# A change to a kernel

A Trainium2 kernel in raw Bass. Each change is traced through the code before it is run; then its result is given, and at the end why.

## The inputs

From the reference program:

~~~python
D_MODEL = 2048
BATCH = 1
SEQ = 256
DEPTH = 1
GRID_W = 64
CTX_LEN = 256
RET_HEADS = 4
RET_DK = 256
RET_DV = 256
GLA_HEADS = 4
GLA_DK = 128
GLA_DV = 256
GLA_LOW_RANK = 16
GLA_GATE_NORM = 16.0
CHUNK = 64
D_FF = ((8 * D_MODEL // 3 + 255) // 256) * 256
ROPE_BASE = 10000.0
EPS = 1e-6
RET_QK = RET_HEADS * RET_DK
RET_VW = RET_HEADS * RET_DV
GLA_KW = GLA_HEADS * GLA_DK
GLA_VW = GLA_HEADS * GLA_DV
SPLIT_SIZES = (RET_QK, RET_VW, GLA_KW, GLA_VW, 2 * GLA_LOW_RANK,
               RET_QK, RET_VW, GLA_KW, GLA_VW, D_MODEL, D_MODEL)
N_CTX_COLS = RET_QK + RET_VW + GLA_KW + GLA_VW + 2 * GLA_LOW_RANK
D_IN = sum(SPLIT_SIZES)
kernel_name = 'hybrid_retention_gla_block'
_drawn_inputs = setup_inputs
def setup_inputs(seed: int = 0) -> dict:
    key = jax.random.key(seed)
    ks = jax.random.split(key, 24)
    f32 = jnp.float32
    def nrm(k, shape, scale):
        return jax.random.normal(k, shape, f32) * scale
    ret_init = np.log(-np.log(1.0 - np.exp(np.linspace(np.log(1.0 / 32), np.log(1.0 / 512), RET_HEADS))))
    ret_decay = jnp.asarray(ret_init, f32)[None, None, :] + nrm(ks[10], (DEPTH, 2, RET_HEADS), 0.05)
    return {
        'x': nrm(ks[0], (BATCH, SEQ, D_MODEL), 1.0),
        'c': nrm(ks[1], (BATCH, D_MODEL), 1.0),
        'ctx': nrm(ks[2], (BATCH, CTX_LEN, D_MODEL), 1.0),
        'c_ctx': nrm(ks[3], (D_MODEL,), 1.0),
        'w_mod': nrm(ks[4], (DEPTH, D_MODEL, 6 * D_MODEL), 0.5 * D_MODEL ** -0.5),
        'b_mod': nrm(ks[5], (DEPTH, 6 * D_MODEL), 0.01),
        'norm_mix_pre': 1.0 + nrm(ks[6], (DEPTH, D_MODEL), 0.05),
        'norm_mix_post': 1.0 + nrm(ks[7], (DEPTH, D_MODEL), 0.05),
        'norm_ffn_pre': 1.0 + nrm(ks[8], (DEPTH, D_MODEL), 0.05),
        'norm_ffn_post': 1.0 + nrm(ks[9], (DEPTH, D_MODEL), 0.05),
        'w_in': nrm(ks[11], (DEPTH, D_MODEL, D_IN), D_MODEL ** -0.5),
        'ret_decay': ret_decay,
        'gla_a_up': nrm(ks[12], (DEPTH, 2, GLA_LOW_RANK, GLA_KW), GLA_LOW_RANK ** -0.5),
        'gla_a_bias': nrm(ks[13], (DEPTH, 2, GLA_KW), 0.01),
        'ret_gn': 1.0 + nrm(ks[14], (DEPTH, RET_VW), 0.05),
        'gla_gn': 1.0 + nrm(ks[15], (DEPTH, GLA_VW), 0.05),
        'w_up_ret': nrm(ks[16], (DEPTH, RET_VW, D_MODEL), RET_VW ** -0.5),
        'w_up_gla': nrm(ks[17], (DEPTH, GLA_VW, D_MODEL), GLA_VW ** -0.5),
        'w_out': nrm(ks[18], (DEPTH, D_MODEL, D_MODEL), D_MODEL ** -0.5),
        'ffn_w_gate': nrm(ks[19], (DEPTH, D_MODEL, D_FF), D_MODEL ** -0.5),
        'ffn_w_up': nrm(ks[20], (DEPTH, D_MODEL, D_FF), D_MODEL ** -0.5),
        'ffn_w_down': nrm(ks[21], (DEPTH, D_FF, D_MODEL), D_FF ** -0.5),
    }
def setup_inputs(seed=0):
    import zlib
    import numpy as np
    out = dict(_drawn_inputs(seed))
    spreads = {}
    factors = {'b_mod': 3.098,
     'norm_mix_post': 3.506,
     'norm_ffn_pre': 2.85,
     'norm_ffn_post': 3.806,
     'gla_a_bias': 8.0,
     'ret_gn': 5.467,
     'gla_gn': 5.275}
    for name, (base, spread) in spreads.items():
        noise = np.random.default_rng([zlib.crc32(name.encode()), seed]).standard_normal(out[name].shape)
        drawn = base * np.exp(spread * noise) if base else spread * noise
        out[name] = __import__('jax').numpy.asarray(drawn.astype(out[name].dtype))
    for name, factor in factors.items():
        out[name] = (out[name] * factor).astype(out[name].dtype)
    return out
~~~

## The kernel

This version passes the check below. Parts that the changes do not touch are left out, as marked.

~~~python
import math
from contextlib import ExitStack
import numpy as np
import concourse.bass as bass
from concourse import mybir
F32 = mybir.dt.float32
F32R = mybir.dt.float32r
U8 = mybir.dt.uint8
ALU = mybir.AluOpType
ACT = mybir.ActivationFunctionType
AX_X = mybir.AxisListType.X
P = 128
D = 2048
KT = D // P
L = 256
MT = L // P
N = 512
RH, RDK = 4, 256
GH, GDK, GDV = 4, 128, 256
LOW = 16
D_FF = ((8 * D // 3 + 255) // 256) * 256
C_RK, C_RV, C_GK, C_GV, C_GA = 0, 1024, 2048, 2560, 3584
C_RQ, C_RG, C_GQ, C_GG, C_GATE_A = 3616, 4640, 5664, 6176, 7200
D_IN = 11296
EPS = 1e-6
GATE_NORM = 16.0
CTX_BLOCKS = C_GA // N
LAT_BLOCKS = (D_IN - C_RQ) // N
FF_BLOCKS = D_FF // N
OUT_BLOCKS = D // N
RAW, SPLIT = 8, 4
MOD_BLOCKS = 8
QUARTERS = 4
LEVELS = [1, 2, 4, 8, 16, 32, 64, 128]
# ... lines 35 to 43 left out
    before = (s < np.arange(L + 1)[None, :]).astype(f).reshape(MT, P, L + 1).transpose(1, 0, 2)
    after = (s > np.arange(L)[None, :]).astype(f).reshape(MT, P, L).transpose(1, 0, 2)
# ... lines 46 to 56 left out
def build(nc, x, c, ctx_in, c_ctx, w_mod, b_mod, norm_mix_pre, norm_mix_post, norm_ffn_pre, norm_ffn_post,
# ... lines 58 to 60 left out
    px = nc.dram_tensor("px", (L, D_IN), F32, kind="Internal").ap()
    pc = nc.dram_tensor("pc", (L, C_GA), F32, kind="Internal").ap()
    kwd = nc.dram_tensor("kwd", (2, L, GH * GDK), F32, kind="Internal").ap()
    gwd = nc.dram_tensor("gwd", (2, D), F32, kind="Internal").ap()
    hsd = nc.dram_tensor("hsd", (L, D), F32, kind="Internal").ap()
    with ExitStack() as ctx:
        cursor = [(nc.sbuf_base + 31) // 32 * 32]
        def at(name, shape, dt, offset):
            return nc.alloc_sbuf_tensor_at(name, shape, dt, offset=offset)
        def keep(name, shape, dt=F32):
            size = math.prod(shape[1:]) * (4 if dt != mybir.dt.uint8 else 1)
            off = cursor[0]
            cursor[0] += (size + 31) // 32 * 32
            return at(name, shape, dt, off)
        sems = {}
        def S(name):
            if name not in sems:
                sems[name] = ctx.enter_context(nc.semaphore(name))
            return sems[name]
# ... lines 80 to 90 left out
        before = keep("before", [P, MT, L + 1])
        after = keep("after", [P, MT, L])
# ... lines 93 to 114 left out
        K = 1024
        def reg(name, shape, kb, dt=F32):
            return at(name, shape, dt, base + kb * K)
# ... lines 118 to 166 left out
        hs = reg("hs", [P, MT, D], 0)
        g1w = reg("g1w", [P, D], 16)
        junk = reg("junk", [P, D], 24)
        diag = reg("diag", [P, MT, P], 32)
# ... lines 171 to 180 left out
        ps = ctx.enter_context(nc.psum_tensor("ps", [P, 8, N], F32))
        psf = ps[:, :, :].rearrange("p b n -> p (b n)")
        def bank(b, n=1):
            return psf[:, b * N:(b + n) * N]
# ... lines 185 to 202 left out
        opening += [("ctx", QUARTERS - 1, e) for e in range(2)]
        mod_end = [opening.index(("mod", n, 7)) for n in range(MOD_BLOCKS)]
        S_CTX = len(opening) - 8
        S_LAT = S_CTX + 8 * CTX_BLOCKS
        S_UP = S_LAT + 8 * LAT_BLOCKS
        S_OUT = S_UP + 8 * OUT_BLOCKS
        S_FFN = S_OUT + 8 * OUT_BLOCKS
        DOWN_SLOTS = D_FF // P // 2
        S_DOWN = S_FFN + 16 * FF_BLOCKS
        block = ctx.enter_context(nc.Block())
        @block.sync
        def _(sp):
            def slot(s, j, src, k, col):
                q = j % RAW
                if isinstance(s, int):
                    s, j = 0, s + j
                    q = j % RAW
                if not isinstance(s, int) or j >= RAW:
                    sp.wait_ge(w_low, s + (j - RAW + 1))
                sp.dma_start(raw[:, q, :, :], src[:, k:k + 2, bass.ds(col, N)]).then_inc(landed[q], 16)
# ... lines 223 to 258 left out
            with sp.Fori(0, FF_BLOCKS) as i:
                for j in range(16):
                    slot(i * 16 + S_FFN, j, w_fg_k if j < 8 else w_fu_k, 2 * (j % 8), i * N)
            for n in range(OUT_BLOCKS):
                for j in range(DOWN_SLOTS):
# ... lines 264 to 273 left out
        def scale_pair(eng, k0):
            for k in (k0, k0 + 1):
                for e in range(2):
                    t = xr_t[:, k, e * L:(e + 1) * L]
                    last = eng.tensor_scalar(t, t, scale1[:, e, k:k + 1], mod_t[:, k, e:e + 1], ALU.mult, ALU.add)
            last.then_inc(S("h1_ready"), 1)
        def low_pair(eng, k):
            eng.wait_ge(S("h1_hi"), k // 2 + 1)
            for e, (lo, hi) in enumerate(((h_lo, h_hi), (hc_lo, hc_hi))):
                last = eng.tensor_tensor(lo[:, k:k + 2, :], xr_t[:, k:k + 2, e * L:(e + 1) * L],
                                         hi[:, k:k + 2, :].bitcast(F32), ALU.subtract)
            last.then_inc(S("h1_lo"), 1)
        @block.gpsimd
        def _(pool):
# ... lines 288 to 292 left out
            for t, k in ((rope, k_rope), (before, k_before), (after, k_after)):
                pool.dma_start(t[:, :, :] if t is not rope else t[:, :, :, :], k).then_inc(S("consts_landed"), 16)
            pool.dma_start(mask_f[:, :, :], k_mask).then_inc(S("consts_landed"), 16)
            pool.memset(ones[:, :], 1.0).then_inc(S("ones_ready"), 1)
# ... lines 297 to 342 left out
            def add_ctx_decay(h):
                pool.wait_ge(S("dctx_exp"), h + 1)
                pool.tensor_tensor(dmat[:, h, 0:2, :], dmat[:, h, 0:2, :], d_ctx[:, h, :, :], ALU.add)\
                    .then_inc(S("dctx_ready"), 1)
            def load(dst, src, col, name):
                pool.dma_start(dst, src[:, :, bass.ds(col, dst.shape[2])]).then_inc(S(name), 16)
            def load_g_qk(h):
                load(g_q[:, :, :], px_t, h * GDK + C_GQ, "g_qk_landed")
                load(g_k[:, :, :], px_t, h * GDK + C_GK, "g_qk_landed")
            def load_g_kw(h):
                for d in range(2):
                    load(g_kw[:, d, :, :], kwd[d].rearrange("(m p) n -> p m n", p=P), h * GDK, "g_v_landed")
            def load_r_kc(h):
                load(r_kc[:, :, :], pc_t, h * RDK + C_RK, "r_kc_landed")
            def load_r_qk(h):
                load(r_q[:, :, :], px_t, h * RDK + C_RQ, "r_qk_landed")
                load(r_k[:, :, :], px_t, h * RDK + C_RK, "r_qk_landed")
            def load_v(h):
                load(g_v[:, 0:2, :], pc_t, h * GDV + C_GV, "g_v_landed")
                load(g_v[:, 2:4, :], px_t, h * GDV + C_GV, "g_v_landed")
                load(r_v[:, 0:2, :], pc_t, h * RDK + C_RV, "r_v_landed")
                load(r_v[:, 2:4, :], px_t, h * RDK + C_RV, "r_v_landed")
            def load_r_gate(h):
                load(r_g[:, :, :], px_t, h * RDK + C_RG, "gates_landed")
            def load_g_gate(h):
                load(g_g[:, :, :], px_t, h * GDV + C_GG, "gates_landed")
# ... lines 369 to 440 left out
                        .then_inc(S(f"gate_landed{g}"), 16)
            pool.wait_ge(w_used, S_OUT)
            pool.dma_start(hs[:, :, :], x.rearrange("(m p) n -> p m n", p=P)).then_inc(S("res_landed"), 16)
            pool.dma_start(g1w[:, :], gwd[0:1, :].broadcast_to([P, D])).then_inc(S("res_landed"), 16)
            pool.wait_ge(S("ssy_ready"), 2)
            pool.tensor_tensor(rstd[:, 0:MT], ssq[:, 0:MT], minus_half[:, 0:MT], ALU.pow).then_inc(S("rstd_ready"), 1)
            for m in range(MT):
                pool.wait_ge(S("hs_ready"), m + 1)
                pool.dma_start(hsd[m * P:(m + 1) * P, :], hs[:, m, :]).then_inc(S("hs_stored"), 16)
            pool.wait_ge(S("ssh_ready"), 1)
            pool.tensor_tensor(rstd[:, 2:4], ssq[:, 2:4], minus_half[:, 0:MT], ALU.pow).then_inc(S("rstd_ready"), 1)
            pool.wait_ge(S("hs_stored"), 16 * MT)
            pool.wait_ge(w_used, S_DOWN)
            pool.wait_ge(S("hid_n_ready"), FF_BLOCKS)
            pool.dma_start(hs2[:, :, :], hsd.rearrange("(m p) n -> p m n", p=P)).then_inc(S("end_landed"), 16)
            pool.dma_start(g2w[:, :], gwd[1:2, :].broadcast_to([P, D])).then_inc(S("end_landed"), 16)
            pool.wait_ge(S("ssy_ready"), 4)
            pool.tensor_tensor(rstd[:, 0:MT], ssq[:, 0:MT], minus_half[:, 0:MT], ALU.pow).then_inc(S("rstd_ready"), 1)
        def chunk_of(n):
            return n // KT, n % KT
        def late_chunk(p):
            return 48 + CHUNK_AT.index(p) if p in CHUNK_AT else None
        CHUNK_AT = [0, 1, 2, 3, 4, 5, 6, 9, 10, 11, 12, 15, 16, 17, 18, 21]
        XR_AT = list(range(15, 23))
        H1_AT = [mod_end[n] + 5 for n in (1, 3, 5)]
        @block.scalar
        def _(act):
            def split(s, j):
                if isinstance(s, int):
                    s, j = 0, s + j
                    act.wait_ge(landed[j % RAW], 16 * (j // RAW + 1))
                else:
                    act.wait_ge(landed[j % RAW], s * 2 + 16 * (j // RAW + 1))
                if not isinstance(s, int) or j >= SPLIT:
                    act.wait_ge(w_used, s + (j - SPLIT + 1))
                act.activation(w_hi[:, j % SPLIT, :, :], raw[:, j % RAW, :, :], ACT.Copy).then_inc(w_high, 1)
            def stage_ctx(b, group):
                act.wait_ge(w_used, b * 8 + (S_CTX + 8))
                for m in range(4):
                    if not isinstance(b, int) or b > 0:
                        act.wait_ge(stored[m], b * 16)
                    act.activation(stage[:, m, :], bank(4 * group + m), ACT.Copy).then_inc(staged[m], 1)
            def store_ctx(b):
                for m in range(4):
                    act.wait_ge(staged[m], b + 1)
                    act.dma_start((px if m < 2 else pc)[m % 2 * P:(m % 2 + 1) * P, bass.ds(b * N, N)], stage[:, m, :])\
                        .then_inc(stored[m], 16)
            def store_lat(i, t):
                for m in range(2):
                    b = 2 * (t % 2) + m
                    act.wait_ge(staged[b], i + (CTX_BLOCKS + t // 2 + 1))
                    act.dma_start(px[m * P:(m + 1) * P, bass.ds(i * (2 * N) + (C_RQ + t * N), N)], stage[:, b, :])\
                        .then_inc(stored[b], 16)
            def stage_lat(i, t):
                act.wait_ge(w_used, i * 16 + (S_LAT + 8 * (t + 1)))
                for m in range(2):
                    b = 2 * (t % 2) + m
                    act.wait_ge(stored[b], i * 16 + 16 * (CTX_BLOCKS + t // 2))
                    act.activation(stage[:, b, :], bank(b), ACT.Copy).then_inc(staged[b], 1)
            def load_chunk(i, n, g, k):
                if not isinstance(i, int) or n >= 2:
                    act.wait_ge(S("wm_used"), i * 16 + (n - 1))
                act.dma_start(wm[:, n % 2, :], w_mod_k[:, k, bass.ds(i * D + (2 + g) * D, D)])\
                    .then_inc(S(f"wm_landed{n % 2}"), 16)
# ... lines 505 to 511 left out
            def take_mod_row(n):
                act.wait_ge(w_used, mod_end[n] + 1)
                act.activation(mod_row[:, n, :], bank(4 + n % 2)[0:4, :], ACT.Copy).then_inc(S("mod_row_ready"), 1)
            def high_pair(k):
                act.wait_ge(S("h1_ready"), k // 2 + 1)
                act.activation(h_hi[:, k:k + 2, :], xr_t[:, k:k + 2, 0:L], ACT.Copy)
                act.activation(hc_hi[:, k:k + 2, :], xr_t[:, k:k + 2, L:2 * L], ACT.Copy).then_inc(S("h1_hi"), 1)
            for s in range(len(opening)):
                if 3 <= s < 7:
                    m = s - 3
                    act.wait_ge(S(f"x_landed{m}"), 16)
                    if m > 0:
                        act.wait_ge(S("square"), m)
                    act.activation(junk0[:, :], xn[:, m, :], ACT.Square, accum_out=ssq[:, m:m + 1]).then_inc(S("square"), 1)
                if s == 7:
                    act.wait_ge(S("consts_landed"), 16 * 5)
                    act.activation(lg[:, :], lg[:, :], ACT.Exp).then_inc(S("lg_exp"), 1)
                if s in (8, 9):
                    act.wait_ge(S("rstd_ready"), 1)
                    for m in (2 * (s - 8),):
                        act.activation(xn[:, m, :], xn[:, m, :], ACT.Copy, scale=rstd[:, m:m + 1]).then_inc(S("x_scaled"), 1)
                if s in XR_AT:
                    k = 2 * XR_AT.index(s) + 1
                    act.wait_ge(S("x_turned"), k + 1)
                    act.activation(xr_t[:, k, :], bank(k % 4), ACT.Copy).then_inc(S("xr_ready_odd"), 1)
                if s - 5 in mod_end:
                    take_mod_row(mod_end.index(s - 5))
                for e in (3, 7):
                    if s - e in H1_AT:
                        high_pair(4 * H1_AT.index(s - e) + 2 * (e // 7))
                split(s, 0)
            take_mod_row(MOD_BLOCKS - 1)
            high_pair(KT - 4)
            high_pair(KT - 2)
            act.wait_ge(S("mod_cols_done"), MOD_BLOCKS)
            load_chunk(0, 0, 0, 0)
            for j in range(8):
                if j == 4:
                    stage_ctx(0, 0)
                if j == 5:
                    store_ctx(0)
                split(S_CTX + 8, j)
                load_chunk(0, j + 1, 0, j + 1)
            with act.Fori(0, 2) as i:
                for u in range(2):
                    for j in range(8):
                        if j == 4:
                            stage_ctx(i * 2 + (1 + u), 1 - u)
                        if j == 5:
                            store_ctx(i * 2 + (1 + u))
                        split(i * 16 + (S_CTX + 16 + 8 * u), j)
                        n = 8 + 8 * u + j + 1
# ... lines 564 to 568 left out
                    store_ctx(5)
                split(S_CTX + 48, j)
                load_chunk(0, 40 + j + 1, *chunk_of(40 + j + 1))
            act.wait_ge(S("ga_landed"), 16)
            act.activation(ga_hi[:, :, :], ga_w[:, :, :], ACT.Copy).then_inc(S("ga_hi_ready"), 1)
            def at_pre(p):
                if p == 3:
                    act.wait_ge(S("ga_done"), 1)
                    act.wait_ge(S("gate_rows_set"), 2)
                    act.activation(al_t[0:2 * LOW, :], bank(4)[0:2 * LOW, :], ACT.Copy).then_inc(S("al_ready"), 1)
                if p in (5, 6, 7, 11, 12, 13):
                    d, step = divmod(p - 5, 6)
                    t = la[:, d, :, :].rearrange("p m n -> p (m n)")
                    if step == 0:
                        act.wait_ge(S("z_done"), d + 1)
                        act.activation(t, bank(4, 4), ACT.Abs).then_inc(S("la_step"), 1)
                    else:
                        act.wait_ge(S("la_step"), 3 * d + step)
                        if step == 1:
                            act.activation(t, t, ACT.Exp, scale=-1.0).then_inc(S("la_step"), 1)
                        else:
                            act.activation(t, t, ACT.Ln, bias=1.0).then_inc(S("la_step"), 1)
                if p in (16, 17):
                    d = p - 16
                    act.wait_ge(S("sums_done"), d + 1)
                    act.activation(cum[:, d, :, :], bank(4, 4).rearrange("p (h n) -> p h n", h=GH)[:, :, 0:L + 1],
                                   ACT.Copy).then_inc(S("cum_ready"), 1)
                if p in (18, 19):
                    d = p - 18
                    act.wait_ge(S("ctx_sums_done"), d + 1)
                    act.activation(kw[:, d, :, :], bank(4 + 2 * d, 2).rearrange("p (m n) -> p m n", m=MT), ACT.Exp,
                                   scale=1.0 / GATE_NORM).then_inc(S("kw_exp"), 1)
                if p == 30:
                    act.wait_ge(S("gw_turned"), 1)
                    act.activation(gw_rows[:, :], bank(5)[0:2 * KT, 0:P], ACT.Copy).then_inc(S("gw_rows_ready"), 1)
                if p in (34, 38, 42, 46):
                    h = (p - 34) // 4
                    if h == 0:
                        act.wait_ge(S("kw_stored"), 32)
                    act.wait_ge(S("dist_sum"), h + 1)
                    act.activation(dmat[:, h, 2:4, :], dmat[:, h, 2:4, :], ACT.Exp)
                    act.activation(dmat[:, h, 0:2, :], dist[:, 2, :, :], ACT.Exp, scale=lg[:, h:h + 1])
                    act.activation(d_ctx[:, h, :, :], dist[:, 3, :, :], ACT.Exp, scale=lg[:, RH + h:RH + h + 1])\
                        .then_inc(S("dctx_exp"), 1)
            for t in range(7):
                for j in range(8):
                    if j == 0 and t == 0:
                        stage_ctx(6, 0)
                    if j == 1 and t == 0:
                        store_ctx(6)
                    if j == 4 and t > 0:
# ... lines 620 to 624 left out
                    n = late_chunk(8 * t + j)
                    if n is not None and n + 1 < 4 * KT:
                        load_chunk(0, n + 1, *chunk_of(n + 1))
            with act.Fori(0, RH) as i:
# ... lines 629 to 673 left out
            def turn_merged(n):
                act.wait_ge(S("turned"), n + 1)
                act.activation(h_hi[:, bass.ds(n * 4, 4), :], bank(4, 2).rearrange("p (q n) -> p q n", q=4), ACT.Copy)\
                    .then_inc(S("turned_hi"), 1)
            def up_block(s, n, prev):
                for j in range(8):
                    if j == 4 and prev is None:
                        stage_lat(0, 14)
                    if j == 5 and prev is None:
                        store_lat(0, 14)
                    if j == 6 and prev is not None:
                        turn_merged(prev)
                    if j >= 6:
                        g = j - 6
# ... lines 688 to 693 left out
            def square_y(n, jk, slots, first):
                pair = 1 - n % 2
                act.wait_ge(w_used, slots)
                for m in range(MT):
                    if first + n + m > 0:
                        act.wait_ge(S("y_square"), 2 * (first + n) + m)
                    act.activation(jk[:, 0:N], bank(2 * pair + m), ACT.Square, accum_out=ssy[:, m, n:n + 1])\
                        .then_inc(S("y_square"), 1)
            for n in range(OUT_BLOCKS):
                for j in range(8):
# ... lines 704 to 708 left out
            for j in range(4):
                split(S_FFN, j)
            square_y(OUT_BLOCKS - 1, junk, S_FFN, 0)
            for m in range(MT):
                act.wait_ge(S("hs_ready"), m + 1)
                act.wait_ge(S("square"), 4 + m)
                act.activation(junk[:, :], hs[:, m, :], ACT.Square, accum_out=ssq[:, 2 + m:3 + m]).then_inc(S("square"), 1)
            def turn_hidden(n):
                act.wait_ge(S("turned"), n + (OUT_BLOCKS + 1))
                act.activation(hid_hi[:, bass.ds(n * 4, 4), :], bank(4, 2).rearrange("p (q n) -> p q n", q=4), ACT.Copy)\
                    .then_inc(S("turned_hi"), 1)
            def ffn_block(s, n, prev):
                for j in range(16):
                    if prev is None and j < 8:
                        act.wait_ge(S("h2_turned"), j + 1)
                        if j >= 2:
                            act.wait_ge(S("h2_lo_ready"), j - 1)
                        for e in range(2):
                            k = 2 * j + e
                            act.activation(h2f[:, j % 2, e, :], bank(4 + j % 4)[:, e * L:(e + 1) * L], ACT.Identity,
                                           scale=mod2[:, 1, k:k + 1], bias=mod2[:, 0, k:k + 1]).then_inc(S("h2f_ready"), 1)
                        act.wait_ge(S("h2f_ready"), 2 * j + 2)
                        act.activation(h_hi[:, 2 * j:2 * j + 2, :], h2f[:, j % 2, :, :], ACT.Copy).then_inc(S("h2_hi_ready"), 1)
                    if prev is not None and j == 6:
                        turn_hidden(prev)
                    if j == 12:
                        act.wait_ge(w_used, n * 16 + (S_FFN + 8))
                        if prev is not None:
                            act.wait_ge(S("hid_n_ready"), n)
                        act.activation(sg[:, :, :], bank(2, 2).rearrange("p (m n) -> p m n", m=MT), ACT.Silu)\
                            .then_inc(S("silu_ready"), 1)
                    if prev is not None or j >= 4:
                        split(s, j)
            act.wait_ge(S("hs_stored"), 16 * MT)
            ffn_block(S_FFN, 0, None)
            with act.Fori(0, FF_BLOCKS - 1) as i:
                ffn_block(i * 16 + (S_FFN + 16), i + 1, i)
            for n in range(OUT_BLOCKS):
                for j in range(DOWN_SLOTS):
                    if n == 0 and j == 6:
                        turn_hidden(FF_BLOCKS - 1)
                    if n > 0 and j == 4:
                        square_y(n - 1, junk2, S_DOWN + n * DOWN_SLOTS, OUT_BLOCKS)
                    split(S_DOWN + n * DOWN_SLOTS, j)
            square_y(OUT_BLOCKS - 1, junk2, S_DOWN + OUT_BLOCKS * DOWN_SLOTS, OUT_BLOCKS)
        @block.vector
        def _(dve):
            def split(s, j):
                if isinstance(s, int):
                    s, j = 0, s + j
                dve.wait_ge(w_high, s + (j + 1))
                dve.tensor_tensor(w_lo[:, j % SPLIT, :, :], raw[:, j % RAW, :, :],
                                  w_hi[:, j % SPLIT, :, :].bitcast(F32), ALU.subtract).then_inc(w_low, 1)
            def add_chunk(i, n, g, k):
                b = n % 2
                a = acc[:, bass.ds(i + g, 1), :].rearrange("p o n -> p (o n)")
                dve.wait_ge(S(f"wm_landed{b}"), i * 128 + 16 * (n // 2 + 1))
                if k == 0:
                    dve.tensor_scalar(a, wm[:, b, :], csil[:, k:k + 1], None, ALU.mult).then_inc(S("wm_used"), 1)
                else:
                    dve.wait_ge(S("wm_used"), i * 16 + n)
                    dve.scalar_tensor_tensor(out=a, in0=wm[:, b, :], scalar=csil[:, k:k + 1], in1=a,
                                             op0=ALU.mult, op1=ALU.add).then_inc(S("wm_used"), 1)
# ... lines 772 to 790 left out
            for s in range(len(opening)):
# ... lines 792 to 802 left out
                if s in XR_AT:
                    k = 2 * XR_AT.index(s)
                    dve.wait_ge(S("x_turned"), k + 1)
                    dve.tensor_copy(xr_t[:, k, :], bank(k % 4)).then_inc(S("xr_ready"), 1)
                if s in H1_AT:
                    modulate(H1_AT.index(s))
                split(s, 0)
            modulate(QUARTERS - 1)
# ... lines 811 to 816 left out
            for j in range(8):
                add_chunk(0, j, 0, j)
                split(S_CTX + 8, j)
            with dve.Fori(0, 2) as i:
                for u in range(2):
                    for j in range(8):
                        n = 8 + 8 * u + j
                        add_chunk(i, n, *chunk_of(n))
                        split(i * 16 + (S_CTX + 16 + 8 * u), j)
            for j in range(8):
                add_chunk(0, 40 + j, *chunk_of(40 + j))
                split(S_CTX + 48, j)
            dve.wait_ge(S("ga_hi_ready"), 1)
            dve.tensor_tensor(ga_lo[:, :, :], ga_w[:, :, :], ga_hi[:, :, :].bitcast(F32), ALU.subtract)\
                .then_inc(S("ga_lo_ready"), 1)
            def at_pre(p):
                if p in (8, 14):
                    d = (p - 8) // 6
                    t = la[:, d, :, :].rearrange("p m n -> p (m n)")
                    dve.wait_ge(S("la_step"), 3 * d + 3)
                    dve.scalar_tensor_tensor(out=t, in0=bank(4, 4), scalar=0.0, in1=t, op0=ALU.min, op1=ALU.subtract)\
                        .then_inc(S("la_ready"), 1)
                if p in (19, 20):
                    d = p - 19
                    dve.wait_ge(S("kw_exp"), d + 1)
                    dve.wait_ge(S("gkc_landed"), 16)
                    dve.tensor_tensor(kw[:, d, :, :], kw[:, d, :, :], gkc[:, :, :], ALU.mult).then_inc(S("kw_ready"), 1)
                if p == 28:
                    dve.wait_ge(S("mod2_done"), 4)
                    m = bank(4)[:, 0:64]
                    dve.tensor_tensor(mod2[:, :, :], m[:, KT:3 * KT].rearrange("p (a k) -> p a k", a=2),
                                      cols2[:, KT:3 * KT].rearrange("p (a k) -> p a k", a=2), ALU.add)\
                        .then_inc(S("mod2_step"), 1)
                    for d, (a, b) in enumerate(((0, 64), (48, 80))):
                        dve.tensor_tensor(gw_cols[:, d, :], m[:, a:a + KT], cols2[:, a:a + KT], ALU.add)\
                            .then_inc(S("mod2_step"), 1)
                    dve.wait_ge(S("mod2_step"), 3)
                    dve.scalar_tensor_tensor(out=mod2[:, 1, :], in0=mod2[:, 1, :], scalar=1.0, in1=cols[:, 3 * KT:4 * KT],
                                             op0=ALU.add, op1=ALU.mult).then_inc(S("mod2_step"), 1)
                    dve.tensor_tensor(gw_cols[:, :, :], gw_cols[:, :, :],
                                      cols2[:, 64:96].rearrange("p (a k) -> p a k", a=2), ALU.mult)\
                        .then_inc(S("mod2_step"), 1)
            for t in range(7):
                for j in range(8):
                    at_pre(8 * t + j)
                    n = late_chunk(8 * t + j)
                    if n is not None:
                        add_chunk(0, n, *chunk_of(n))
                    split(S_LAT + 8 * t, j)
# ... lines 866 to 869 left out
                    def view(d, a):
                        return cum[:, d, bass.ds(i, 1), a:a + L].rearrange("p o (b u e) -> p (o b) u e", u=2, e=h)
                    def mid(d):
                        return view(d, 0)[:, :, 1, 0:1].broadcast_to([P, n, h])
# ... lines 874 to 880 left out
            def hold(n):
                dve.memset(spare[:, n:n + 1], 0.0)
            def weigh(i, r):
                dve.wait_ge(S("g_exp_ready"), i * 2 + (r + 1))
                for a in range(2):
                    last = dve.tensor_tensor(g_arg[:, a, :, :], g_arg[:, a, :, :],
                                             g_qkt[:, a:a + 1, :].broadcast_to([P, 4, L]), ALU.mult)
                last.then_inc(S("g_qk_ready"), 1)
# ... lines 889 to 1008 left out
            with dve.Fori(0, OUT_BLOCKS - 1) as i:
                for j in range(8):
                    merge(j, i)
                    split(i * 8 + (S_UP + 8), j)
            def scale_y(n, yy, w, first):
                pair = 1 - n % 2
                dve.wait_ge(S("y_square"), 2 * (first + n + 1))
                if first + n == 0:
                    dve.wait_ge(S("res_landed"), 32)
                if first > 0 and n == 0:
                    dve.wait_ge(S("end_landed"), 32)
                dve.tensor_tensor(yy[:, :, n * N:(n + 1) * N], bank(2 * pair, 2).rearrange("p (m n) -> p m n", m=MT),
                                  w[:, n * N:(n + 1) * N].rearrange("p (o n) -> p o n", o=1).broadcast_to([P, MT, N]),
                                  ALU.mult).then_inc(S("y_scaled"), 1)
            for n in range(OUT_BLOCKS):
                for j in range(8):
                    if n == 0:
                        merge(j, OUT_BLOCKS - 1)
                    if n > 0 and j == 5:
                        scale_y(n - 1, y, g1w, 0)
                    split(S_OUT + 8 * n, j)
            for j in range(4):
                split(S_FFN, j)
            scale_y(OUT_BLOCKS - 1, y, g1w, 0)
            def mean_squares(r):
                dve.tensor_reduce(ssq[:, 0:MT], ssy[:, :, :], AX_X, ALU.add).then_inc(S("ssy_ready"), 1)
                dve.wait_ge(S("ssy_ready"), 2 * r - 1)
                dve.tensor_scalar(ssq[:, 0:MT], ssq[:, 0:MT], 1.0 / D, EPS, ALU.mult, ALU.add).then_inc(S("ssy_ready"), 1)
            mean_squares(1)
            dve.wait_ge(S("rstd_ready"), 2)
            dve.wait_ge(S("y_scaled"), OUT_BLOCKS)
            for m in range(MT):
                dve.scalar_tensor_tensor(out=hs[:, m, :], in0=y[:, m, :], scalar=rstd[:, m:m + 1], in1=hs[:, m, :],
                                         op0=ALU.mult, op1=ALU.add).then_inc(S("hs_ready"), 1)
            dve.wait_ge(S("square"), 4 + MT)
            dve.tensor_scalar(ssq[:, 2:4], ssq[:, 2:4], 1.0 / D, EPS, ALU.mult, ALU.add).then_inc(S("ssh_ready"), 1)
            dve.wait_ge(S("rstd_ready"), 3)
            for m in range(MT):
                dve.tensor_scalar(diag[:, m, :], ident[:, :], rstd[:, 2 + m:3 + m], None, ALU.mult).then_inc(S("diag_ready"), 1)
            def hidden(j, n):
                if j == 4:
                    dve.wait_ge(w_used, n * 16 + (S_FFN + 16))
                    dve.wait_ge(S("silu_ready"), n + 1)
                    dve.tensor_tensor(hid_n[:, :, :], bank(0, 2).rearrange("p (m n) -> p m n", m=MT), sg[:, :, :], ALU.mult)\
                        .then_inc(S("hid_n_ready"), 1)
                if j == 6:
                    hh = bass.ds(n * 4, 4)
                    dve.wait_ge(S("turned_hi"), n + (OUT_BLOCKS + 1))
                    dve.tensor_tensor(hid_lo[:, hh, :], bank(4, 2).rearrange("p (q n) -> p q n", q=4),
                                      hid_hi[:, hh, :].bitcast(F32), ALU.subtract).then_inc(S("turned_lo"), 1)
            for j in range(16):
                if j < 8:
                    dve.wait_ge(S("h2_hi_ready"), j + 1)
                    dve.tensor_tensor(h_lo[:, 2 * j:2 * j + 2, :], h2f[:, j % 2, :, :],
                                      h_hi[:, 2 * j:2 * j + 2, :].bitcast(F32), ALU.subtract).then_inc(S("h2_lo_ready"), 1)
                if j >= 4:
                    split(S_FFN, j)
            with dve.Fori(0, FF_BLOCKS - 1) as i:
                for j in range(16):
                    hidden(j, i)
                    split(i * 16 + (S_FFN + 16), j)
            for n in range(OUT_BLOCKS):
                for j in range(DOWN_SLOTS):
                    if n == 0:
                        hidden(j, FF_BLOCKS - 1)
                    if n > 0 and j == 5:
                        scale_y(n - 1, y2, g2w, OUT_BLOCKS)
                    split(S_DOWN + n * DOWN_SLOTS, j)
            scale_y(OUT_BLOCKS - 1, y2, g2w, OUT_BLOCKS)
            mean_squares(2)
            dve.wait_ge(S("rstd_ready"), 4)
            dve.wait_ge(S("y_scaled"), 2 * OUT_BLOCKS)
            for m in range(MT):
                for n in range(OUT_BLOCKS):
                    t = y2[:, m, n * N:(n + 1) * N]
                    dve.scalar_tensor_tensor(out=t, in0=t, scalar=rstd[:, m:m + 1], in1=hs2[:, m, n * N:(n + 1) * N],
                                             op0=ALU.mult, op1=ALU.add).then_inc(S("final_ready"), 1)
        @block.tensor
        def _(pe):
            def products(s, j, k, last_k, tiles, first_bank):
                if isinstance(s, int):
                    s, j = 0, s + j
                q = j % SPLIT
                pe.wait_ge(w_low, s + (j + 1))
                for e in range(2):
                    for n, (hi, lo, m) in enumerate(tiles):
                        o = bank(first_bank + n)
                        kk, c = k + e, slice(m * P, (m + 1) * P)
                        pe.matmul(o, hi[:, kk, c], w_hi[:, q, e, :], start=kk == 0, stop=False)
                        pe.matmul(o, hi[:, kk, c], w_lo[:, q, e, :], start=False, stop=False)
                        last = pe.matmul(o, lo[:, kk, c], w_hi[:, q, e, :], start=False, stop=kk == last_k)
                last.then_inc(w_used, 1)
                return last
            LAT = [(h_hi, h_lo, 0), (h_hi, h_lo, 1)]
            CTX = LAT + [(hc_hi, hc_lo, 0), (hc_hi, hc_lo, 1)]
# ... lines 1104 to 1108 left out
            def take_mod_columns(n):
                pe.wait_ge(S("mod_row_ready"), n + 1)
                if n == 0:
                    pe.wait_ge(S("cols_ready"), 4)
                if n % 2 == 0 and n > 0:
                    pe.wait_ge(S("mod_ready"), n)
                for r in range(4):
                    k = (n % 2) * KT + (n // 2) * 4 + r
                    last = pe.matmul(bank(6)[:, 2 * k:2 * k + 2], mod_row[:, n, r * P:(r + 1) * P], take[:, :],
                                     start=True, stop=True)
                last.then_inc(S("mod_cols_done"), 1)
            for s, (kind, n, j) in enumerate(opening):
                if kind == "mod":
# ... lines 1122 to 1124 left out
                    for e in range(2):
                        k = 2 * j + e
                        for w in (w_hi, w_lo):
                            last = pe.matmul(bank(4 + n % 2)[0:4, :], c4[:, :, k], w[:, s % SPLIT, e, :],
                                             start=k == 0 and w is w_hi, stop=k == KT - 1 and w is w_lo)
                    last.then_inc(w_used, 1)
                else:
# ... lines 1132 to 1136 left out
                if s + 5 in XR_AT:
                    if s + 5 == XR_AT[0]:
                        pe.wait_ge(S("x_scaled"), 2)
                        pe.wait_ge(S("x_scaled_odd"), 2)
                        pe.wait_ge(S("cols_ready"), 4)
                    for k in (2 * XR_AT.index(s + 5), 2 * XR_AT.index(s + 5) + 1):
                        if k >= 4:
                            pe.wait_ge(S("xr_ready_odd" if k % 2 else "xr_ready"), (k - 4) // 2 + 1)
# ... lines 1145 to 1147 left out
                if s - 2 in mod_end and s < mod_end[-1]:
                    take_mod_columns(mod_end.index(s - 2))
                if s == mod_end[-1]:
                    take_mod_columns(MOD_BLOCKS - 1)
            def ctx_block(s, b, group):
                if not isinstance(b, int) or b >= 2:
                    pe.wait_ge(staged[3], b + (-1))
                for j in range(8):
                    products(s, j, 2 * j, KT - 1, CTX, 4 * group)
# ... lines 1157 to 1159 left out
                for u in range(2):
                    ctx_block(i * 16 + (S_CTX + 16 + 8 * u), i * 2 + (2 + u), u)
            ctx_block(S_CTX + 48, 6, 0)
            pe.wait_ge(staged[3], 6)
            pe.wait_ge(S("ga_lo_ready"), 1)
            for n, (hi, lo) in enumerate(((h_hi, h_lo), (hc_hi, hc_lo))):
                o = bank(4)[0:2 * LOW, n * L:(n + 1) * L]
                for k in range(KT):
                    pe.matmul(o, ga_hi[:, k, :], hi[:, k, :], start=k == 0, stop=False)
                    pe.matmul(o, ga_hi[:, k, :], lo[:, k, :], start=False, stop=False)
                    last = pe.matmul(o, ga_lo[:, k, :], hi[:, k, :], start=False, stop=k == KT - 1)
            last.then_inc(S("ga_done"), 1)
            def at_pre(p):
                if p in (4, 10):
                    d = (p - 4) // 6
                    pe.wait_ge(S("al_ready"), 1)
                    pe.wait_ge(S("a_up_landed"), 48)
                    if d == 1:
                        pe.wait_ge(S("la_ready"), 1)
                    for m in range(4):
                        last = pe.matmul(bank(4 + m), al_t[:, m * P:(m + 1) * P], a_up[:, d, :], start=True, stop=True)
                    last.then_inc(S("z_done"), 1)
                if p in (15, 16):
                    d = p - 15
                    pe.wait_ge(S("la_ready"), 2)
                    if d == 1:
                        pe.wait_ge(S("cum_ready"), 1)
                    for h in range(GH):
                        for m in range(MT):
                            last = pe.matmul(bank(4 + h)[:, 0:L + 1], la[:, d, m, h * GDK:(h + 1) * GDK],
                                             before[:, m, :], start=m == 0, stop=m == MT - 1)
                    last.then_inc(S("sums_done"), 1)
                if p in (17, 18):
                    d = p - 17
                    pe.wait_ge(S("cum_ready"), 2)
                    for q in range(MT):
                        for m in range(MT):
                            t = (after if d == 0 else before)[:, m, q * P:(q + 1) * P]
                            last = pe.matmul(bank(4 + 2 * d + q), t, la[:, d, 2 + m, :], start=m == 0, stop=m == MT - 1)
                    last.then_inc(S("ctx_sums_done"), 1)
                if p in range(24, 28):
                    g = p - 24
                    pe.wait_ge(S("wm_used"), 4 * KT)
                    pe.wait_ge(S("kw_exp"), 2)
                    for k in range(KT):
                        last = pe.matmul(bank(4)[:, g * KT + k:g * KT + k + 1], acc[:, g, k * P:(k + 1) * P], ones[:, :],
                                         start=True, stop=True)
                    last.then_inc(S("mod2_done"), 1)
                if p == 29:
                    pe.wait_ge(S("mod2_step"), 5)
                    pe.transpose(bank(5)[0:2 * KT, 0:P], gw_cols[:, :, :].rearrange("p a k -> p (a k)"), ident[:, :])\
                        .then_inc(S("gw_turned"), 1)
            def wait_pair(i, t):
                if isinstance(i, int) and i == 0 and t < 2:
                    pe.wait_ge(staged[3], CTX_BLOCKS)
                else:
                    pe.wait_ge(staged[2 * (t % 2) + 1], i + (CTX_BLOCKS + t // 2))
            def lat_block(s, i, t, at):
                wait_pair(i, t)
                for j in range(8):
                    products(s, j, 2 * j, KT - 1, LAT, 2 * (t % 2))
                    at(j)
# ... lines 1222 to 1317 left out
            def head_pass(s, i):
                for u in range(2):
                    for j in range(8):
                        p = 8 * u + j + 4
                        if j == 0:
                            wait_pair(i, 7 + u)
                        products(s, 8 * u + j, 2 * j, KT - 1, LAT, 2 * ((7 + u) % 2))
                        if p < 16:
                            at_head(i, p)
                        elif not isinstance(i, int):
                            at_head(i + 1, p - 16)
# ... lines 1329 to 1335 left out
            def turn_columns(src, ready, freed, n):
                pe.wait_ge(S(ready), n + 1)
                if freed is not None:
                    pe.wait_ge(S(freed), n)
                for q in range(4):
                    for m in range(MT):
                        last = pe.transpose(bank(4, 2)[:, q * L + m * P:q * L + (m + 1) * P],
                                            src[:, m, q * P:(q + 1) * P], ident[:, :])
                last.then_inc(S("turned"), 1)
            def up_block(s, n, prev, first_prev):
                for g in range(2):
                    pe.wait_ge(S("o_lo_ready"), g + 1)
                    if prev is None:
                        pe.wait_ge(staged[3 - 2 * g], 14 + g)
                    else:
                        pe.wait_ge(S(f"gate_used{g}"), n)
                    for j in range(4):
                        tiles = [(o_hi[:, g], o_lo[:, g], 0), (o_hi[:, g], o_lo[:, g], 1)]
                        products(s, 4 * g + j, 2 * j, 7, tiles, 2 - 2 * g)
                        if prev is not None and g == 0 and j == 2:
                            turn_columns(mg, "mg_ready", None if first_prev else "turned_lo", prev)
            up_block(S_UP, 0, None, False)
            with pe.Fori(0, OUT_BLOCKS - 1) as i:
                up_block(i * 8 + (S_UP + 8), i + 1, i, True)
            for n in range(OUT_BLOCKS):
                if n < 2:
                    pe.wait_ge(S(f"gate_used{n}"), OUT_BLOCKS)
                else:
                    pe.wait_ge(S("y_scaled"), n - 1)
                for j in range(8):
                    if n == 0 and j in (0, 6):
                        pe.wait_ge(S("turned_lo"), 3 if j == 0 else 4)
                    products(S_OUT + 8 * n, j, 2 * j, KT - 1, LAT, 2 * (1 - n % 2))
                    if n == 0 and j == 2:
                        turn_columns(mg, "mg_ready", None, OUT_BLOCKS - 1)
            for j in range(8):
                if j == 0:
                    pe.wait_ge(S("diag_ready"), MT)
                if j >= 4:
                    pe.wait_ge(S("h2_hi_ready"), j - 3)
                for e in range(2):
                    for m in range(MT):
                        last = pe.matmul(bank(4 + j % 4)[:, e * L + m * P:e * L + (m + 1) * P],
                                         hs[:, m, (2 * j + e) * P:(2 * j + e + 1) * P], diag[:, m, :], start=True, stop=True)
                last.then_inc(S("h2_turned"), 1)
            def ffn_block(s, n, prev):
                for g in range(2):
                    if prev is not None:
                        pe.wait_ge(S("silu_ready" if g == 0 else "hid_n_ready"), n)
                    else:
                        pe.wait_ge(S("y_scaled"), OUT_BLOCKS)
                    for j in range(8):
                        if prev is None and g == 0:
                            pe.wait_ge(S("h2_lo_ready"), j + 1)
                        products(s, 8 * g + j, 2 * j, KT - 1, LAT, 2 - 2 * g)
                        if prev is not None and g == 0 and j == 2:
                            turn_columns(hid_n, "hid_n_ready", None, prev)
            ffn_block(S_FFN, 0, None)
            with pe.Fori(0, FF_BLOCKS - 1) as i:
                ffn_block(i * 16 + (S_FFN + 16), i + 1, i)
            for n in range(OUT_BLOCKS):
                if n == 0:
                    pe.wait_ge(S("silu_ready"), FF_BLOCKS)
                elif n == 1:
                    pe.wait_ge(S("hid_n_ready"), FF_BLOCKS)
                else:
                    pe.wait_ge(S("y_scaled"), OUT_BLOCKS + n - 1)
                HID = [(hid_hi, hid_lo, 0), (hid_hi, hid_lo, 1)]
                for j in range(DOWN_SLOTS):
                    if n == 0 and j in (0, 20):
                        pe.wait_ge(S("turned_lo"), OUT_BLOCKS + FF_BLOCKS - (j == 0))
                    products(S_DOWN + n * DOWN_SLOTS, j, 2 * j, D_FF // P - 1, HID, 2 * (1 - n % 2))
                    if n == 0 and j == 2:
                        turn_columns(hid_n, "hid_n_ready", None, FF_BLOCKS - 1)
WIDE = ["w_mod", "b_mod", "norm_mix_pre", "norm_mix_post", "norm_ffn_pre", "norm_ffn_post", "w_in", "ret_decay",
        "gla_a_up", "gla_a_bias", "ret_gn", "gla_gn", "w_up_ret", "w_up_gla", "w_out", "ffn_w_gate", "ffn_w_up",
        "ffn_w_down"]
def kernel(**inputs):
# ... lines 1414 to 1421 left out
    args = {n: nc.dram_tensor(f"in_{n}", a.shape, mybir.dt.from_np(a.dtype), kind="ExternalInput").ap()
            for n, a in arrays.items()}
    out = nc.dram_tensor("result", (L, D), F32, kind="ExternalOutput").ap()
# ... lines 1425 to 1428 left out
~~~

## The check

Each version is built for the chip and then run in the instruction-level simulator with its race detector on. The run must end, and the outputs must be finite and agree with the reference within bounds. A version can fail by a data race, a semaphore race, a deadlock, NaN or inf, wrong values, a read of memory that it has not written, or a refusal by the build. The simulator fills memory that was never written with NaN and refuses most reads of bytes that still belong to an earlier tile.

## Change 1, to the kernel above

~~~diff
--- before.py
+++ after.py
@@ -739,8 +739,8 @@
                             .then_inc(S("silu_ready"), 1)
                     if prev is not None or j >= 4:
                         split(s, j)
+            ffn_block(S_FFN, 0, None)
             act.wait_ge(S("hs_stored"), 16 * MT)
-            ffn_block(S_FFN, 0, None)
             with act.Fori(0, FF_BLOCKS - 1) as i:
                 ffn_block(i * 16 + (S_FFN + 16), i + 1, i)
             for n in range(OUT_BLOCKS):
@@ -1029,12 +1029,12 @@
                     split(S_OUT + 8 * n, j)
             for j in range(4):
                 split(S_FFN, j)
-            scale_y(OUT_BLOCKS - 1, y, g1w, 0)
             def mean_squares(r):
                 dve.tensor_reduce(ssq[:, 0:MT], ssy[:, :, :], AX_X, ALU.add).then_inc(S("ssy_ready"), 1)
                 dve.wait_ge(S("ssy_ready"), 2 * r - 1)
                 dve.tensor_scalar(ssq[:, 0:MT], ssq[:, 0:MT], 1.0 / D, EPS, ALU.mult, ALU.add).then_inc(S("ssy_ready"), 1)
             mean_squares(1)
+            scale_y(OUT_BLOCKS - 1, y, g1w, 0)
             dve.wait_ge(S("rstd_ready"), 2)
             dve.wait_ge(S("y_scaled"), OUT_BLOCKS)
             for m in range(MT):
@@ -1074,8 +1074,8 @@
                     if n > 0 and j == 5:
                         scale_y(n - 1, y2, g2w, OUT_BLOCKS)
                     split(S_DOWN + n * DOWN_SLOTS, j)
+            mean_squares(2)
             scale_y(OUT_BLOCKS - 1, y2, g2w, OUT_BLOCKS)
-            mean_squares(2)
             dve.wait_ge(S("rstd_ready"), 4)
             dve.wait_ge(S("y_scaled"), 2 * OUT_BLOCKS)
             for m in range(MT):
@@ -1368,7 +1368,7 @@
                     products(S_OUT + 8 * n, j, 2 * j, KT - 1, LAT, 2 * (1 - n % 2))
                     if n == 0 and j == 2:
                         turn_columns(mg, "mg_ready", None, OUT_BLOCKS - 1)
-            for j in range(8):
+            def turn_h2(j):
                 if j == 0:
                     pe.wait_ge(S("diag_ready"), MT)
                 if j >= 4:
@@ -1378,6 +1378,8 @@
                         last = pe.matmul(bank(4 + j % 4)[:, e * L + m * P:e * L + (m + 1) * P],
                                          hs[:, m, (2 * j + e) * P:(2 * j + e + 1) * P], diag[:, m, :], start=True, stop=True)
                 last.then_inc(S("h2_turned"), 1)
+            for j in range(3):
+                turn_h2(j)
             def ffn_block(s, n, prev):
                 for g in range(2):
                     if prev is not None:
@@ -1388,6 +1390,8 @@
                         if prev is None and g == 0:
                             pe.wait_ge(S("h2_lo_ready"), j + 1)
                         products(s, 8 * g + j, 2 * j, KT - 1, LAT, 2 - 2 * g)
+                        if prev is None and g == 0 and j < 5:
+                            turn_h2(j + 3)
                         if prev is not None and g == 0 and j == 2:
                             turn_columns(hid_n, "hid_n_ready", None, prev)
             ffn_block(S_FFN, 0, None)
~~~

### Trace

1. Hunks in order.
 - ACT: `act.wait_ge(S("hs_stored"), 16 * MT)` moves from before to after `ffn_block(S_FFN, 0, None)`. It touches `hs`, `sg`, `h2f`, `h_hi`.
 - DVE, first pass: `mean_squares(1)` now precedes `scale_y(OUT_BLOCKS - 1, y, g1w, 0)`. It touches `ssy`, `ssq`, `y`, banks 0-1, `y_square`, `ssy_ready`.
 - DVE, second pass: `mean_squares(2)` now precedes the last `scale_y` of `y2`, with the same buffers.
 - PE: the 8-trip loop becomes `turn_h2(j)`, called three times ahead and then after products 0 to 4. It touches banks 4-7, `hs`, `diag`, `h2_turned`.

2. ACT wait: can block 0 write bytes that the store DMA still reads from `hs`? ACT's block 0 writes `h2f`, `h_hi`, `sg` and, in its splits, `w_hi`.
 - Old code wrote `h2f[:, 0]` once `h2_turned` reached 1, while later turns still read `hs` columns from 256 up. A 512-float `h2f[:, 0]` inside `hs` would therefore already race, so `h2f` lies elsewhere.
 - `hid_hi` is first written by `turn_hidden(0)` inside the Fori, after the moved wait.
 - `hid_n` in DVE's trip 0 comes at j=4, after `split(S_FFN+16, 3)`, whose `w_high` comes from ACT past the moved wait.
 - `sg` is placed on lines left out; whether it shares bytes with `hs` is not printed. That point stays open.

3. PE interleave: can it deadlock? Turns 0-2 give `h2_turned`=3.
 - Product 0 needs `h2_lo_ready`>=1, which needs turn 0; turn 3 follows.
 - Product 1 needs turn 1; turn 4 waits `h2_hi_ready`>=1, already implied.
 - Product 4 needs `w_low` S_FFN+5. ACT's split 4 comes after its j=4 step, which needs `h2_turned`>=5, met after product 1. That split also needs `w_used`>=S_FFN+1, given by product 0.
 - Product 7 needs ACT j=7, hence `h2_turned`=8, given by turn 7 after product 4. Its split needs `w_used` S_FFN+4, given by product 3.
 Every dependency points backwards, so there is no cycle.

4. PE banks: products of g=0 accumulate in banks 2 and 3, while turns use `bank(4 + j % 4)`. A turn's `start=True` clears bits only in its own bank (the Trainium skill, PSUM page), so the open groups survive. Reuse of bank 4 by turn 4 still waits `h2_hi_ready`>=1, which follows both ACT reads through `h2f_ready`. `sg` waits `w_used` S_FFN+8, after turn 7. This hunk closes.

5. DVE first pass: who writes what `mean_squares(1)` reads? `dve.tensor_reduce(ssq[:, 0:MT], ssy[:, :, :], ...)` reads all four columns n=0..3 for both m. ACT writes them: `accum_out=ssy[:, m, n:n + 1]` with `.then_inc(S("y_square"), 1)`, so the totals are 2, 4, 6, 8 after n=0..3.
 - `mean_squares` holds no wait on `y_square`; its only wait is on its own `ssy_ready`.
 - DVE's waits come from `scale_y`: n=0 waits 2, n=1 waits 4, n=2 waits 6 (the latter during block n=3 at j=5). The wait for 8 is inside `scale_y(3)`, now placed after the reduction.

6. Does another wait cover columns 3? DVE's last waits before the reduction are `split(S_FFN, 0..3)`, each on `w_high`, up to S_FFN+4. On ACT those four splits are issued before `square_y(OUT_BLOCKS - 1, junk, S_FFN, 0)`. The `w_high` increment therefore precedes the two Square instructions and says nothing of their completion. `res_landed` and `w_used` do not stand in either. So the DVE read of `ssy[:, 0:2, 3]` and the ACT writes of those bytes have no ordering in either direction.

7. How close in time? ACT's split 3 already waits `w_used`>=S_FFN, so the squares follow it directly: two of 512 elements, about 0.6 µs each by the ScalarE page. DVE meanwhile does its last fp32 subtraction of 1024 elements, a little over 1 µs. The accesses fall close together; the reduction may see column 3 of m=1 unwritten or just written. Either way the pair is unordered.

8. Second pass: the last wait before `mean_squares(2)` is `y_square`>=14 from `scale_y(2)`. The final squares bring it to 16 and follow ACT's last split. The same hole appears; a read there could take the first pass's column 3.

9. Ranking: the unordered `ssy` read against ACT's accumulator write in `mean_squares(1)` exists on every schedule and is met first. Its repeat in `mean_squares(2)` comes next. An unwritten-column read or wrong values are possible consequences; the `sg` placement is only an open point. The forecast is a data race on `ssy`.

Verdict before the run: it fails with a data race (chance of passing: 3 in 100).

### Result

The version failed with a data race.

~~~text
RaceCondition: Single-core race (core 0)
READ(ssy_77) without proper synchronization with prior op WRITE(ssy_77) which is Activation instruction #629, but this READ is only synchronized with Activation instructions through #628.
Prior Instruction I-2840 : ACT Activation wait:S[y_square]>=6 out=[dt.float32@junk_132_set:[[2048, 128], [1, 512]], dt.float32@ssy_77_set+3:[[8, 128], [1, 1]]] in=[dt.float32@ps_set:[[4096, 128], [1, 512]], 0, 1, 0] func=ActivationFunctionType.Square  update:S[y_square]++1
Current Instruction I-4572 : DVE TensorReduce out=[dt.float32@ssq_74_set:[[4, 128], [1, 2]]] in=[dt.float32@ssy_77_set:[[8, 128], [4, 2], [1, 4]]] op=AluOpType.add axis=AxisListType.X  update:S[ssy_ready]++1
~~~

## Trying a fix

Step 6 found this. I-2840, Activation #629, writes `ssy` offset 3 (m=0, n=3; `y_square`>=6); I-4572 reduces that column, synchronized only through #628. Step 8's second pass has the same gap. `mean_squares(r)` must itself await `y_square`: 8, then 16.

~~~diff
--- before.py
+++ after.py
@@ -1031,4 +1031,5 @@
                 split(S_FFN, j)
             def mean_squares(r):
+                dve.wait_ge(S("y_square"), 2 * OUT_BLOCKS * r)
                 dve.tensor_reduce(ssq[:, 0:MT], ssy[:, :, :], AX_X, ALU.add).then_inc(S("ssy_ready"), 1)
                 dve.wait_ge(S("ssy_ready"), 2 * r - 1)
~~~

The wait counts all eight squares of a pass, so both reductions follow every write they read, and the new order stays. No cycle arises: ACT's last squares need PE products and splits already issued by DVE, not the delayed `scale_y`. Later `y_square` increments are chained behind the counted ones. The remaining risk is the moved `hs_stored` wait: if `sg` shares bytes with `hs`, a second race shows. Chance of passing: 80 in 100.

The patched version passed the check.

The run confirms that the wait in `mean_squares` removes the race and that no other shows; nothing ran on a chip. It cures the fault and adds only the order that the reduction's inputs need, so the new order stays. The forecast's risk over `sg` did not show. The second call of `mean_squares` raised no message of its own before the patch, but the same line covers it.

## Why change 1 failed

The rule that decides the case: an instruction has to be ordered after the last write of the data that it reads, here by a wait for that write's count, in the instruction's own function or earlier on its engine. In the passing kernel `scale_y(OUT_BLOCKS - 1, y, g1w, 0)` ran first, and its `dve.wait_ge(S("y_square"), 2 * (first + n + 1))` protected a `tensor_reduce` that has no such wait. The Trainium skill's architecture page says engines synchronize only through semaphores, so a chip could also sum a stale column.

The trace in hindsight. The forecast of a race on `ssy` was right, and step 6 decided it. In step 8, "the last wait" holds only for `y_square`: the `split` waits on `w_high` for the remaining slots of the last block come after it, and they do not cover the final squares of `ssy` either. The ACT calls of `square_y` for n=0 to 2 in the first pass sit on left-out lines, so step 5's totals rest partly on those. Step 2 left the placement of `sg` open; the patched version keeps the moved `hs_stored` wait and the interleaved turns, and its run showed no race there.

To carry over. When an instruction is moved ahead of a neighbour on the same engine, check whether that neighbour's wait was the one ordering the instruction's inputs. If it was, the moved instruction needs another wait ahead of it on its engine, its own or an earlier one, that covers the last write it reads, or an explicit drain or barrier that does.
